# A change to a kernel

A Trainium2 kernel in Tile. Each change is traced through the code before it is run; then its result is given, and at the end why.

## The inputs

From the reference program:

~~~python
D_MODEL = 1024
BATCH = 1
SEQ = 256
DEPTH = 2
HEAD_DIM = 64
ATT_HEADS = D_MODEL // 128
ATT_WIDTH = ATT_HEADS * HEAD_DIM
DILATED_CONFIGS = ((128, 1), (512, 4), (2048, 16))
BLOCK = 128
ROPE_THETA = 10000.0
RWKV_HEAD = 64
RWKV_HEADS = D_MODEL // 128
RWKV_WIDTH = RWKV_HEADS * RWKV_HEAD
DECAY_LORA = 64
AAA_LORA = 64
GATE_LORA = 128
RWKV_COLS = 3 * RWKV_WIDTH + DECAY_LORA + AAA_LORA + GATE_LORA
GMLP_CHUNK = 128
GMLP_GROUPS = 8
GMLP_WIDTH = D_MODEL // 2
GMLP_GROUP_DIM = GMLP_WIDTH // GMLP_GROUPS
N_BRANCH = 3
IN_COLS = 3 * ATT_WIDTH + RWKV_COLS + 2 * GMLP_WIDTH + N_BRANCH * D_MODEL
D_FF = 2816
CONV_WIDTH = 3
RMS_EPS = 1e-6
LN_EPS = 1e-5
GN_EPS = 64e-5
N_HEADS = 8
KV_HEADS = 2
GROUP = N_HEADS // KV_HEADS
Q_DIM = N_HEADS * HEAD_DIM
KV_DIM = KV_HEADS * HEAD_DIM
WINDOW = 128
NUM_BUCKETS = 32
MAX_DISTANCE = 128
CONV_DIM = 512
CONV_WIDTH_2 = 31
N_BRANCHES = 2
GATE_DIM = N_BRANCHES * D_MODEL
PLE_DIM = 256
NEG_INF = -1e9
def setup_inputs(seed=0):
    out = dict(first_inputs(seed))
    for name, value in second_inputs(seed + 1).items():
        if name != "x":
            out[name + "_2"] = value
    return out
def setup_inputs(seed=0):
    import zlib
    import numpy as np
    out = dict(_drawn_inputs(seed))
    spreads = {}
    factors = {'norm_mix': 3.244,
     'rwkv_w_up': 8.0,
     'rwkv_a0': 8.0,
     'rwkv_k_k': 6.893,
     'rwkv_k_a': 5.451,
     'rwkv_gn_w': 8.0,
     'rwkv_gn_b': 8.0,
     'gmlp_ln_g': 8.0,
     'gmlp_ln_b': 8.0,
     'gmlp_b_s': 6.561,
     'ffn_conv_b': 8.0,
     'rel_bias_2': 8.0,
     'norm_ffn1_2': 5.476,
     'norm_mix_2': 6.201,
     'q_norm_2': 8.0,
     'k_norm_2': 8.0,
     'sink_2': 8.0,
     'conv_b_2': 12.279,
     'conv_ln_g_2': 20.535,
     'conv_ln_b_2': 20.197,
     'norm_ffn2_2': 6.141,
     'norm_pe_2': 64.0}
    for name, (base, spread) in spreads.items():
        noise = np.random.default_rng([zlib.crc32(name.encode()), seed]).standard_normal(out[name].shape)
        drawn = base * np.exp(spread * noise) if base else spread * noise
        out[name] = __import__('jax').numpy.asarray(drawn.astype(out[name].dtype))
    for name, factor in factors.items():
        out[name] = (out[name] * factor).astype(out[name].dtype)
    return out
~~~

## The kernel

This version passes the check below. Parts that the changes do not touch are left out, as marked.

~~~python
from contextlib import ExitStack
import math
import numpy as np
import concourse.bass as bass
import concourse.tile as tile
from concourse import mybir
F32 = mybir.dt.float32
F32R = mybir.dt.float32r
AF = mybir.ActivationFunctionType
ALU = mybir.AluOpType
AX = mybir.AxisListType
PSUM = bass.MemoryType.PSUM
DRAM = bass.MemoryType.DRAM
MUL, ADD, SUB, MAX = ALU.mult, ALU.add, ALU.subtract, ALU.max
S = 256
D = 1024
NF = 22
DEPTH = 2
NT = 511
C1 = -0.5 * math.exp(-0.5)
ADA_EVERY = 0.65
PTAPS = 8
FILL = ((0, 1), ())
PBANKS = (4, 2, 2)
PACE = (0.4, 1.4)
VA = {}
VB = {}
def _cols(table, spec):
    at = 0
    for name, n in spec:
        table[name] = at
        at += n
    return at
NVA = _cols(VA, [("norm_mix", 8), ("norm_ffn", 8), ("mu", 14), ("w0", 4), ("a0", 4), ("k_k", 4), ("k_a", 4),
                 ("r_k", 4), ("gn_w", 4), ("gn_b", 4), ("cw0", 22), ("cw1", 22), ("cw2", 22), ("cb", 22), ("ada", 48), ("ln_g", 4), ("ln_b", 4)])
NVB = _cols(VB, [("norm_ffn1", 8), ("norm_mix", 8), ("norm_ffn2", 8), ("norm_pe", 8), ("qn", 4), ("kn", 1),
                 ("cw", 124), ("cb", 4), ("lg", 4), ("lb", 4)])
CA = {}
NCA = _cols(CA, [("ident", 128), ("blk", 128), ("blk2", 2), ("smask", 128), ("lev", 384), ("eye", 64), ("scan", 256),
                 ("cos", 256), ("sin", 256), ("lnc", 384), ("causal", 128)])
class K:
    def __init__(self, tc, ctx, ins):
        self.tc, self.nc, self.ins = tc, tc.nc, ins
        E = ctx.enter_context
        self.const = E(tc.tile_pool(name="const", bufs=1))
        self.xp = E(tc.tile_pool(name="xp", bufs=9))
        self.hp = E(tc.tile_pool(name="hp", bufs=17))
        self.wk = E(tc.tile_pool(name="wk", bufs=5))
        self.pm = E(tc.tile_pool(name="pm", bufs=PBANKS[0], space=PSUM))
        self.pa = E(tc.tile_pool(name="pa", bufs=PBANKS[1], space=PSUM))
        self.pr = E(tc.tile_pool(name="pr", bufs=PBANKS[2], space=PSUM))
        self.dr = E(tc.tile_pool(name="dr", bufs=1, space=DRAM))
        self.n = 0
        self.bg = []
        self.pj = {}
        self.due = 0.0
        self.wps = []
        self.turn = {"raw": 0, "split": 0}
        nc = self.nc
        self.ones = self.const.tile([128, 128], F32, name="ones")
        nc.vector.memset(self.ones, 1.0 / D)
        self.cols = {}
        self.ca = self.const.tile([128, NCA], F32, name="ca")
    def load_ident(self):
        self.nc.sync.dma_start(self.ca[:, :128], self.ins["ca"][:, :128])
    def load_consts(self):
        m = CA["cos"]
        self.nc.sync.dma_start(self.ca[:, 128:m], self.ins["ca"][:, 128:m])
        self.nc.sync.dma_start(self.ca[:, m:], self.ins["ca"][:, m:])
    def c(self, name, n):
        return self.ca[:, CA[name]:CA[name] + n]
    def k(self, value):
        if value not in self.cols:
            t = self.const.tile([128, 1], F32, name=f"k{len(self.cols)}")
            self.nc.vector.memset(t, value)
            self.cols[value] = t
        return self.cols[value]
    def nm(self, p="t"):
        self.n += 1
        return f"{p}{self.n}"
    def x1(self):
        return self.xp.tile([128, S], F32, tag="x", name=self.nm("x"))
    def tmp(self, n=512):
        if n <= S:
            return self.wk.tile([128, S], F32, tag="t1", name=self.nm("t"), bufs=8)[:, :n]
        return self.wk.tile([128, 512], F32, tag="t2", name=self.nm("t"), bufs=4)[:, :n]
    def h1(self):
        return self.hp.tile([128, S], F32, tag="h", name=self.nm("h"))
    def ps(self):
        return self.pm.tile([128, 512], F32, tag="mm", name=self.nm("ps"))
    def rec(self):
        return self.pr.tile([128, 512], F32, tag="rec", name=self.nm("rec"))
    def aux(self):
        return self.pa.tile([128, 512], F32, tag="aux", name=self.nm("aux"))
    def ring(self, kind):
        pools = [(p, n) for p, nr, ns in self.wps for n in [nr if kind == "raw" else ns] if n]
        order = [(p, n) for r in range(max(n for _, n in pools)) for p, n in pools if r < n]
        i = self.turn[kind]
        self.turn[kind] += 1
        return order[i % len(order)]
    def wload(self, src, n):
        nc = self.nc
        step = 1024 if n % 1024 == 0 else 768
        parts = []
        for a in range(0, n, step):
            m = min(n - a, step)
            p, b = self.ring("raw")
            raw = p.tile([128, 1024], F32, tag="raw", bufs=b, name=self.nm("raw"))
            nc.sync.dma_start(raw[:, :m], src[:, a:a + m])
            p, b = self.ring("split")
            hi = p.tile([128, 1024], F32R, tag="hi", bufs=b, name=self.nm("hi"))
            lo = p.tile([128, 1024], F32R, tag="lo", bufs=b, name=self.nm("lo"))
            nc.scalar.copy(hi[:, :m], raw[:, :m])
            nc.vector.tensor_tensor(lo[:, :m], raw[:, :m], hi[:, :m], SUB)
            parts.append((hi, lo))
        self.tick()
        def get(c, w=128):
            i, o = c // step, c % step
            return parts[i][0][:, o:o + w], parts[i][1][:, o:o + w]
        return get
    def tick(self, step=ADA_EVERY):
        self.due += step
        while self.due >= 1:
            self.due -= 1
            if self.bg:
                self.bg.pop(0)()
    def weights(self, pool, raw, split):
        self.wps.append((pool, raw, split))
    def mm3(self, ps, w, x, first, last):
        mm = self.nc.tensor.matmul
        mm(ps, w[0], x[0], start=first, stop=False)
        mm(ps, w[0], x[1], start=False, stop=False)
        mm(ps, w[1], x[0], start=False, stop=last)
    def fpair(self, w, x, kt, cols, ps=None):
        ps = self.ps() if ps is None else ps
        for i, c in enumerate(cols):
            for k in range(kt):
                self.mm3(ps[:, i * S:(i + 1) * S], w(c + k * 128), x[k], k == 0, k == kt - 1)
        return ps
    def fmulti(self, ws, x, kt, cols):
        ps = [[self.ps()[:, :S], self.aux()[:, :S]] for _ in ws]
        for k in range(kt):
            for w, p in zip(ws, ps):
                for i, c in enumerate(cols):
                    self.mm3(p[i], w(c + k * 128), x[k], k == 0, k == kt - 1)
        return ps
    def tpair(self, w, x, tt):
        ps = self.ps()
        mm = self.nc.tensor.matmul
        sl = slice(tt * 128, tt * 128 + 128)
        for k in range(8):
            h, l = w(k * 256, 256)
            mm(ps[:, :256], x[k][0][:, sl], h, start=k == 0, stop=False)
            mm(ps[:, :256], x[k][1][:, sl], h, start=False, stop=False)
            mm(ps[:, :256], x[k][0][:, sl], l, start=False, stop=k == 7)
        return ps
    def split(self, src, scale=None, pool=None, tag="h", **kw):
        nc = self.nc
        pool = pool or self.hp
        h = pool.tile([128, S], F32R, tag=tag, name=self.nm("h"), **kw)
        l = pool.tile([128, S], F32R, tag=tag, name=self.nm("l"), **kw)
        if scale is None:
            nc.scalar.copy(h, src)
            nc.vector.tensor_tensor(l, src, h, SUB)
        else:
            nc.scalar.activation(h, src, AF.Copy, scale=scale)
            nc.vector.scalar_tensor_tensor(l, src, scale, h, MUL, SUB)
        return h, l
    def mean_sq(self, x, scale=None, tail=False):
        nc = self.nc
        acc, last = None, None
        for k in range(8):
            sq = self.tmp(S)
            if scale is None:
                nc.scalar.square(sq, x[k])
            else:
                nc.scalar.activation(sq, x[k], AF.Square, scale=scale[:, k:k + 1])
            if k == 7 and tail:
                last = sq
                break
            if acc is not None:
                nc.vector.tensor_tensor(sq, acc, sq, ADD)
            acc = sq
        ps = self.aux()
        parts = [acc] if last is None else [acc, last]
        for t in range(2):
            for i, a in enumerate(parts):
                nc.tensor.matmul(ps[:, t:t + 1], a[:, t * 128:t * 128 + 128], self.ones[:, 0:1], start=i == 0, stop=i == len(parts) - 1)
        return ps[:, :2]
    def rms(self, x, spread=True, tail=False, both=False):
        r = self.inv_rms(self.mean_sq(x, None, tail))
        b = self.spread(r, spread)
        return (r, b) if both else b
    def inv_rms(self, ms):
        nc = self.nc
        r = self.wk.tile([128, 4], F32, tag="st", name=self.nm("rc"), bufs=4)[:, :2]
        nc.scalar.activation(r, ms, AF.Sqrt, bias=self.k(1e-6))
        nc.vector.reciprocal(r, r)
        return r
    def spread(self, r, copy=True):
        nc = self.nc
        ps = self.aux()
        for t in range(2):
            nc.tensor.matmul(ps[:, t * 128:t * 128 + 128], r[:, t:t + 1].to_broadcast([128, 128]), self.c("ident", 128), start=True, stop=True)
        if not copy:
            return ps[:, :S]
        o = self.wk.tile([128, S], F32, tag="rstd", name=self.nm("r"), bufs=2)
        nc.scalar.copy(o, ps[:, :S])
        return o
    def headsum(self, sq, n, ps=None):
        nc = self.nc
        ps = self.aux() if ps is None else ps
        for i in range(n):
            for t in range(2):
                o = (i * 2 + t) * 2
                nc.tensor.matmul(ps[:, o:o + 2], sq[:, i * S + t * 128:i * S + t * 128 + 128], self.c("blk2", 2), start=True, stop=True)
        return ps[:, :n * 4]
    def headback(self, r, i, ps):
        nc = self.nc
        for t in range(2):
            o = (i * 2 + t) * 2
            nc.tensor.matmul(ps[:, t * 128:t * 128 + 128], r[:, o * 64:o * 64 + 128], self.c("ident", 128), start=True, stop=True)
    def headrstd(self, sq, n, scale, eps, ps=None):
# ... lines 224 to 226 left out
        v = self.wk.tile([128, 20], F32, tag="hr", name=self.nm("hv"), bufs=8)[:, :m]
        nc.vector.tensor_scalar(v, ps, scale, eps, MUL, ADD)
        r = self.wk.tile([128, 20], F32, tag="hr", name=self.nm("hr"), bufs=8)[:, :m]
        nc.scalar.sqrt(r, v)
        nc.vector.reciprocal(r, r)
        u = self.wk.tile([128, 20], F32, tag="hr", name=self.nm("hu"), bufs=8)[:, :m]
# ... lines 233 to 235 left out
        w = self.tmp(m * 64)
        nc.vector.tensor_tensor(v3(w, m), r.unsqueeze(2).to_broadcast([128, m, 64]), u.unsqueeze(2).to_broadcast([128, m, 64]), MUL)
        return w
class Order:
    def __init__(self, pace):
        self.pace = pace
        self.now = 0.0
        self.live = []
        self.done = set()
    def add(self, name, gen, delay=0.5):
        self.live.append([self.now + delay, len(self.live), name, gen])
    def _step(self, e):
        try:
            e[0] = max(e[0], self.now - 2.0) + self.pace * next(e[3])
        except StopIteration:
            self.live.remove(e)
            self.done.add(e[2])
    def advance(self, dt):
        self.now += dt
        while self.live:
            e = min(self.live, key=lambda q: q[0])
            if e[0] > self.now:
                break
            self._step(e)
    def finish(self, *names):
        while not all(n in self.done for n in names):
            e = min(self.live, key=lambda q: q[0])
            self.now = max(self.now, e[0])
            self._step(e)
def v3(t, a):
    return t.rearrange("p (a b) -> p a b", a=a)
def ada_task(G, l, f, mods, cact):
    def run():
        nc = G.nc
        p, b = G.ring("raw")
        raw = p.tile([128, D], F32, tag="raw", bufs=b, name=G.nm("raw"))
        nc.sync.dma_start(raw, G.ins["w_ada"][l, f // 2, :, (f % 2) * D:(f % 2) * D + D])
        nc.vector.scalar_tensor_tensor(raw, raw, 1.0, cact, MUL, MUL, accum_out=mods[f // 8][:, f % 8:f % 8 + 1])
    return run
class LayerA:
    def __init__(self, G, l, pool, cact, first=None, late=None):
        nc = G.nc
        self.G, self.l = G, l
        self.pool = p = pool
        self.vec = p.tile([128, NVA], F32, tag="vec", name=G.nm("vec"))
        nc.sync.dma_start(self.vec, G.ins["va"][l])
        self.mods = [p.tile([128, 8], F32, tag=f"mod{i}", name=G.nm("mod")) for i in range(6)]
        self.lora = p.tile([128, 512], F32, tag="lora", name=G.nm("lora"), bufs=1)
        self.gup = p.tile([128, 512], F32, tag="gup", name=G.nm("gup"), bufs=1)
        if first is None:
            self.load_small()
        else:
            for n, j in enumerate((0, 4, 1, 5, 2, 6, 3, 7)):
                if n == 6:
                    late()
                raw = first.tile([128, 2, D], F32, tag="ada", bufs=8, name=G.nm("raw"))
                nc.sync.dma_start(raw, v3(G.ins["w_ada"][l, j], 2))
                for h in range(2):
                    f = 2 * j + h
                    nc.vector.scalar_tensor_tensor(raw[:, h, :], raw[:, h, :], 1.0, cact, MUL, MUL, accum_out=self.mods[f // 8][:, f % 8:f % 8 + 1])
        G.bg += [ada_task(G, l, f, self.mods, cact) for f in range(0 if first is None else 16, 48)]
    def load_small(self):
        G = self.G
        G.nc.sync.dma_start(self.lora, G.ins["lora"][self.l])
        G.nc.sync.dma_start(self.gup, G.ins["g_up"][self.l])
    def col(self, name, i=0):
        return self.vec[:, VA[name] + i:VA[name] + i + 1]
    def cols(self, name, n):
        return self.vec[:, VA[name]:VA[name] + n]
def mod_cols(G, L, i, norm):
    nc = G.nc
    sh = L.pool.tile([128, 8], F32, tag=f"sh{i}", name=G.nm("sh"))
    a = L.pool.tile([128, 8], F32, tag=f"am{i}", name=G.nm("am"))
    at = VA["ada"] + 24 * i
    for k in range(0, 8, 2):
        c = slice(k, k + 2)
        nc.vector.tensor_tensor(sh[:, c], L.mods[3 * i][:, c], L.vec[:, at + k:at + k + 2], ADD)
        nc.vector.tensor_tensor(a[:, c], L.mods[3 * i + 1][:, c], L.vec[:, at + 8 + k:at + 10 + k], ADD)
        nc.vector.scalar_tensor_tensor(a[:, c], a[:, c], 1.0, L.vec[:, VA[norm] + k:VA[norm] + k + 2], ADD, MUL)
    return a, sh
def gate_cols(G, L, i, factor):
    nc = G.nc
    g = L.pool.tile([128, 8], F32, tag=f"gt{i}", name=G.nm("gt"))
    nc.vector.tensor_tensor(g, L.mods[3 * i + 2], L.vec[:, VA["ada"] + 24 * i + 16:VA["ada"] + 24 * i + 24], ADD)
    if factor != 1.0:
        nc.vector.tensor_scalar(g, g, factor, None, MUL)
    return g
def modulated(G, x, a, sh):
    nc = G.nc
    r = G.rms(x, False, True)
    out = []
    for k in range(8):
        t = G.tmp(S)
        nc.vector.tensor_tensor(t, x[k], r, MUL)
        nc.scalar.activation(t, t, AF.Identity, scale=a[:, k:k + 1], bias=sh[:, k:k + 1])
        out.append(G.split(t))
    return out
def halves(ps):
    return ps if isinstance(ps, list) else [ps[:, :S], ps[:, S:]]
def shifted(G, L, ps, ids, mp, tag, bufs):
    nc = G.nc
    z = mp.tile([128, 2, S], F32, tag=tag, name=G.nm("z"), bufs=bufs)
    for i, f in enumerate(ids):
        p = halves(ps)[i]
        nc.scalar.activation(z[:, i, :], p, AF.Copy, scale=L.omm[:, f:f + 1])
        nc.vector.scalar_tensor_tensor(z[:, i, 1:], p[:, :S - 1], L.col("mu", f), z[:, i, 1:], MUL, ADD)
    return z
BUFS = dict(P=1, iP=1, kkn=1, kp=1, BK=1, AR=2, bv=2, uv=8, SA=1, SR=2, BT=2, AT=2, Q=4, R=2, X=2, Y=2, W=2, ST=3, y=2)
def rwkv_pair(G, L, mp, p, zk, zr, zv, zwa, tw, sg, out, O):
    while p and f"inv{p - 1}" not in O.done:
        yield 0.5
    nc = G.nc
# ... lines 348 to 353 left out
    def big(tag, shape):
        return mp.tile([128] + shape, F32, tag=tag, name=G.nm(tag), bufs=BUFS[tag])
    def ch(t):
        return t.rearrange("p (c j) -> p c j", j=64)
# ... lines 358 to 380 left out
    rin = G.wk.tile([128, 20], F32, tag="hr", name=G.nm("rin"), bufs=8)[:, :4]
# ... lines 382 to 384 left out
    rw = G.tmp(S)
    nc.vector.tensor_copy(v3(rw, 4), rin.unsqueeze(2).to_broadcast([128, 4, 64]))
    yield 0.8
    ps = G.rec()
# ... lines 389 to 398 left out
    BK = big("BK", [2, 4, 64])
# ... lines 400 to 402 left out
    AR = big("AR", [4, 2, 64])
# ... lines 404 to 406 left out
    Pe = G.wk.tile([128, 4], F32, tag="Pe", name=G.nm("Pe"), bufs=2)
# ... lines 408 to 417 left out
    UV = [big("uv", [128]) for _ in range(4)]
# ... lines 419 to 425 left out
    def stack(c):
        return BK[:, c // 2, 2 * (c % 2):2 * (c % 2) + 2, :]
    SA, SR = big("SA", [2, 4, 64]), big("SR", [2, 4, 64])
    for h in range(2):
# ... lines 430 to 435 left out
        for i, o in enumerate((SA, SR)):
            tt(o[:, h, :, :], p4[:, :, i, :], G.c("smask", 128)[:, 64 * i:64 * i + 64].unsqueeze(1).to_broadcast([128, 4, 64]), MUL)
    BT = big("BT", [4, 128])
    ps = G.rec()
# ... lines 440 to 443 left out
    WV = big("W", [2, 128])
    ps = G.rec()
    for c in range(4):
        bu, bw = (64, 0) if c % 2 == 0 else (0, 64)
        for h in range(2):
            o = (c // 2) * 128 + 64 * h
# ... lines 450 to 452 left out
    AT = big("AT", [4, 64])
# ... lines 454 to 456 left out
    def lev(m):
        return G.ca[:, CA["lev"] + 64 * m:CA["lev"] + 64 * m + 64].unsqueeze(1).to_broadcast([128, 4, 64])
    yield 0.6
    Q = big("Q", [4, 64])
    tt(Q, AT, lev(0), MUL)
    tt(Q, Q, G.c("eye", 64).unsqueeze(1).to_broadcast([128, 4, 64]), ADD)
    for m in range(1, 6):
        yield 0.7
        R = big("R", [4, 64])
        nc.vector.transpose(R.rearrange("p a b -> p (a b)"), Q.rearrange("p a b -> p (a b)"))
        X = big("X", [4, 64])
# ... lines 468 to 474 left out
        Y = big("Y", [S])
# ... lines 476 to 484 left out
        Q = nQ
# ... lines 486 to 489 left out
    ST = None
    for c in range(4):
        bu = 64 if c % 2 == 0 else 0
        U = UV[c]
        Wc = WV[bu:bu + 64, c // 2, :]
        if ST is not None:
            for h in range(2):
                bs = 64 * h
# ... lines 498 to 509 left out
        if c < 3:
# ... lines 511 to 515 left out
            nST = big("ST", [64])
            if ST is None:
                ts(nST, pss[:, :64], Pe[:, c:c + 1], None, MUL)
            else:
                tt(nST, pss[:, :64], ST, ADD)
                ts(nST, nST, Pe[:, c:c + 1], None, MUL)
        psy = G.rec()
        for h in range(2):
            bs = 64 * h
            o = psy[bs:bs + 64, 0:64]
            mm(o, U[:, bs:bs + 64], SR[:, h, c, :], start=True, stop=ST is None)
            if ST is not None:
                mm(o, ST[bs:bs + 64, :], AR[bs:bs + 64, c, 1, :], start=False, stop=True)
        yield 0.4
        nc.scalar.copy(y[:, c * 64:c * 64 + 64], psy[:, :64])
        if c < 3:
            ST = nST
# ... lines 533 to 549 left out
    o = mp.tile([128, S], F32, tag="yr", name=G.nm("yr"), bufs=4)
    stt(o, y, L.col("gn_b", p), ps[:, :S], ADD, MUL)
    out[p] = o
def rope(G, mp, ps):
    nc = G.nc
    tt = nc.vector.tensor_tensor
    rot = G.tmp()
    for q, s in ((0, 32), (32, 0), (64, 96), (96, 64)):
        nc.scalar.copy(rot[q:q + 32, :], ps[s:s + 32, :])
    qk = mp.tile([128, 512], F32, tag="qk", name=G.nm("qk"), bufs=2)
    tt(v3(qk, 2), v3(ps, 2), G.c("cos", S).unsqueeze(1).to_broadcast([128, 2, S]), MUL)
    tt(v3(rot, 2), v3(rot, 2), G.c("sin", S).unsqueeze(1).to_broadcast([128, 2, S]), MUL)
    tt(qk, qk, rot, ADD)
    return qk
def attention_a(G, mp, qk, V, pair, out, O):
    while pair >= 2 and f"t{pair - 2}" not in O.done:
        yield 0.5
    nc = G.nc
# ... lines 568 to 571 left out
    for hh in range(2):
# ... lines 573 to 579 left out
        st = G.wk.tile([128, 4], F32, tag="st", name=G.nm("st"), bufs=4)
# ... lines 581 to 611 left out
def mix_a(G, L, x, l, mp, pre, dbg=None):
# ... lines 613 to 620 left out
    L.omm = L.pool.tile([128, 14], F32, tag="omm", name=G.nm("omm"))
    nc.vector.tensor_scalar(L.omm, L.cols("mu", 14), -1.0, 1.0, MUL, ADD)
    L.half = L.pool.tile([128, 16], F32, tag="halfc", name=G.nm("halfc"))
    L.w0h, L.a0h, L.kah, L.okah = (L.half[:, 4 * i:4 * i + 4] for i in range(4))
# ... lines 625 to 628 left out
    L.lnb = L.pool.tile([128, 4], F32, tag="lnb", name=G.nm("lnb"))
    nc.vector.tensor_scalar(L.lnb, L.cols("ln_b", 4), float(D), None, MUL)
    L.rkblk = []
    for p in range(4):
        t = mp.tile([128, 128], F32, tag=f"rkb{p}", name=G.nm("rkb"))
        nc.vector.tensor_scalar(t, G.c("blk", 128), 64.0, L.col("r_k", p), MUL, MUL)
        L.rkblk.append(t)
    def pair(i):
        return G.fpair(G.wload(w_in[l, i], 2048), h, 8, (0, 1024))
    O = Order(PACE[0])
    cost = 5.2
    first = G.fmulti(pre or [G.wload(w_in[l, i], 2048) for i in (12, 6)], h, 8, (0, 1024))
    zg = shifted(G, L, first[0], (12, 13), mp, "zg", 1)
    zwa, zgg = zg[:, 0, :], zg[:, 1, :]
    tw = zwa
# ... lines 644 to 649 left out
    V = [mp.tile([128, 512], F32, tag="V", name=G.nm("V"), bufs=2) for _ in range(2)]
    gv = []
    gu = []
    def z_kr(p):
        zkr[p] = shifted(G, L, pair(6 + p) if p else first[1], (4 + p, p), mp, "zkr", 3)
        O.advance(cost)
    def z_v(j):
        z = shifted(G, L, first[2] if j == 0 and len(first) > 2 else pair(10 + j), (8 + 2 * j, 9 + 2 * j), mp, "zv", 1)
        zv[2 * j], zv[2 * j + 1] = z[:, 0, :], z[:, 1, :]
        O.advance(cost)
    def start(p):
        O.add(f"r{p}", rwkv_pair(G, L, mp, p, zkr[p][:, 0, :], zkr[p][:, 1, :], zv[p], zwa, tw, sg, yr, O), 1.0)
    def values(i):
        w = G.wload(w_in[l, 4 + i], 2048)
        for t in range(2):
            ps = G.tpair(w, h, t)
            nc.scalar.copy(V[t][:, i * 256:i * 256 + 256], ps[:, :256])
            O.advance(cost / 2)
    def heads(i):
        qk = rope(G, mp, pair(i))
        O.add(f"a{i}", attention_a(G, mp, qk, V, i, ya, O), 2.5)
        O.advance(cost)
    def gmlp_v():
        gv.extend(mp.tile([128, 512], F32, tag="V", name=G.nm("gv"), bufs=2) for _ in range(2))
        for i in range(2):
            w = G.wload(w_in[l, 15 + i], 2048)
            for t in range(2):
                ps = G.tpair(w, h, t)
                act(gv[t][:, i * 256:i * 256 + 256], ps[:, :256], AF.Gelu_apprx_tanh)
                O.advance(cost / 2)
    def gmlp_u(i):
        u = mp.tile([128, 2, S], F32, tag="qk", name=G.nm("gu"), bufs=2)
        act(u, v3(pair(13 + i), 2), AF.Gelu_apprx_tanh)
        gu.append(u)
        O.advance(cost)
    def gmlp_bias():
        tt(ws, ws, G.c("causal", 128).unsqueeze(1).to_broadcast([128, 8, 128]), MUL)
        yield 1.5
        for p in range(4):
            ps = G.aux()
            for g in range(2):
                mm(ps[:, g * 128:g * 128 + 128], G.ones, ws[:, 2 * p + g, :], start=True, stop=True)
            yield 0.7
            for g in range(2):
                o = bsp[64 * g:64 * g + 64, p, :]
                stt(o, ps[64 * g:64 * g + 64, g * 128:g * 128 + 128], L.lnb[64 * g:64 * g + 64, p:p + 1], o, MUL, ADD)
    def gmlp_norm(t):
        st = G.wk.tile([128, 6], F32, tag="bn", name=G.nm("bn"), bufs=2)
        nc.vector.bn_stats(st, gv[t])
        ag = G.wk.tile([128, 4], F32, tag="ag", name=G.nm("ag"), bufs=2)
        nc.vector.bn_aggr(ag[:, 0:2], st)
        yield 1.0
        act(ag[:, 2:3], ag[:, 1:2], AF.Sqrt, bias=G.k(1e-5))
        yield 0.5
        nc.vector.reciprocal(ag[:, 2:3], ag[:, 2:3])
        nc.vector.tensor_scalar(gv[t], gv[t], ag[:, 0:1], ag[:, 2:3], SUB, MUL)
    def gmlp_out():
        for p in range(4):
            ps = G.aux()
            for t in range(2):
                for g in range(2):
                    mm(ps[64 * g:64 * g + 64, t * 128:t * 128 + 128], gv[t][:, (2 * p + g) * 64:(2 * p + g) * 64 + 64],
                       ws[:, 2 * p + g, :], start=True, stop=True)
            yield 0.8
            s = G.tmp(S)
            stt(v3(s, 2), v3(ps[:, :S], 2), L.col("ln_g", p), bsp[:, p, :].unsqueeze(1).to_broadcast([128, 2, 128]), MUL, ADD)
            tt(s, s, gu[p // 2][:, p % 2, :], MUL)
            yg[p] = G.split(s, pool=mp, tag="ys", bufs=9)
    merged = [None] * 4
    def gates(n):
        out = []
        for dp in range(4):
            g = mp.tile([128, 512], F32, tag="gate", name=G.nm("gate"), bufs=4)
            act(g, pair(17 + 4 * n + dp), AF.Tanh, scale=0.5)
            out.append(g)
            O.advance(cost)
        return out
    def branch(n, y, gate):
        for dp in range(4):
            if dp % 2 == 0:
                w = G.wload(G.ins["w_branch"][l, n, dp // 2], 2048)
            ps = G.fpair(w, y, 4, ((dp % 2) * 1024, (dp % 2) * 1024 + 512))
            if merged[dp] is None:
                merged[dp] = mp.tile([128, 512], F32, tag="mg", name=G.nm("mg"), bufs=4)
                stt(merged[dp], gate[dp], 1.0, ps, ADD, MUL)
            else:
                stt(gate[dp], gate[dp], 1.0, ps, ADD, MUL)
                tt(merged[dp], merged[dp], gate[dp], ADD)
            O.advance(cost / 2)
# ... lines 739 to 748 left out
    ws = mp.tile([128, 8, 128], F32, tag="ws", name=G.nm("ws"), bufs=1)
    nc.sync.dma_start(ws, G.ins["w_s"][l])
    bsp = mp.tile([128, 4, 128], F32, tag="bsp", name=G.nm("bsp"), bufs=1)
    for g in range(8):
        nc.sync.dma_start(bsp[64 * (g % 2):64 * (g % 2) + 64, g // 2, :], G.ins["b_s"][l, g:g + 1, :].to_broadcast([64, 128]))
    heads(0)
    z_kr(3)
# ... lines 756 to 777 left out
    for dp in range(4):
        for i in range(2):
            ms.append(G.split(merged[dp][:, i * S:(i + 1) * S]))
    gt = gate_cols(G, L, 0, 0.5)
    out = []
    for dp in range(4):
        w = G.wload(G.ins["w_out"][l, dp], 2048)
        for i in range(2):
            ps = G.ps()
            G.fpair(w, ms, 8, (1024 * i,), ps)
            o = G.x1()
            stt(o, ps[:, :S], gt[:, 2 * dp + i:2 * dp + i + 1], x[2 * dp + i], MUL, ADD)
            out.append(o)
    if dbg:
        dbg(locals())
    return out
def down(G, s, w_out, evac):
    out = []
    for d in range(8):
        ps = G.ps()
        for c in range(2):
            w = G.wload(w_out[d, c], 11 * 128)
            for k in range(11):
                G.mm3(ps[:, :S], w(k * 128), s[c * 11 + k], c + k == 0, c == 1 and k == 10)
        o = G.x1()
        evac(d, o, ps[:, :S])
        out.append(o)
    return out
def ffn_a(G, L, x, l, mp):
    nc = G.nc
    stt = nc.vector.scalar_tensor_tensor
    am, sh = mod_cols(G, L, 1, "norm_ffn")
    if l in FILL[1]:
        project(G, l, mp)
    h = modulated(G, x, am, sh)
    if l in FILL[0]:
        project(G, l, mp)
    s = []
    first = G.fmulti([G.wload(G.ins["ffn_up"][l, f], 2048) for f in range(2)], h, 8, (0, 1024))
    for f in range(NF):
        ps = first[f] if f < 2 else G.fpair(G.wload(G.ins["ffn_up"][l, f], 2048), h, 8, (0, 1024))
        a, g = halves(ps)
        t = G.tmp(S)
        nc.scalar.activation(t, a, AF.Identity, scale=L.col("cw2", f), bias=L.col("cb", f))
        stt(t[:, 1:], a[:, :S - 1], L.col("cw1", f), t[:, 1:], MUL, ADD)
        stt(t[:, 2:], a[:, :S - 2], L.col("cw0", f), t[:, 2:], MUL, ADD)
        nc.scalar.activation(t, t, AF.Gelu_apprx_tanh)
        nc.vector.tensor_tensor(t, t, g, MUL)
        s.append(G.split(t, pool=mp, tag="s", bufs=46))
    gt = gate_cols(G, L, 1, 1.0)
    return down(G, s, G.ins["ffn_down"][l], lambda d, o, ps: stt(o, ps, gt[:, d:d + 1], x[d], MUL, ADD))
class LayerB:
    def __init__(self, G, l, pool):
        nc = G.nc
        self.vec = pool.tile([128, NVB], F32, tag="vecb", name=G.nm("vec"))
        nc.sync.dma_start(self.vec, G.ins["vb"][l])
        self.sink = pool.tile([128, 8], F32, tag="sink", name=G.nm("sink"))
        nc.sync.dma_start(self.sink, G.ins["sink"][l].to_broadcast([128, 8]))
    def col(self, name, i=0):
        return self.vec[:, VB[name] + i:VB[name] + i + 1]
def norm_b(G, L, x, norm):
    xs = [G.split(x[k], L.col(norm, k)) for k in range(8)]
    return xs, G.rms(x)
def ffn_b(G, xs, r, x, w_in, w_out, mp):
    nc = G.nc
    rb = r.unsqueeze(1).to_broadcast([128, 2, S])
    s = []
    for f in range(NF):
        ps = G.fpair(G.wload(w_in[f], 2048), xs, 8, (0, 1024))
        gu = G.tmp()
        nc.vector.tensor_tensor(v3(gu, 2), v3(ps, 2), rb, MUL)
        sg = G.tmp(S)
        nc.scalar.activation(sg, gu[:, :S], AF.Silu)
        nc.vector.tensor_tensor(sg, sg, gu[:, S:], MUL)
        s.append(G.split(sg, pool=mp, tag="s", bufs=46))
    return down(G, s, w_out, lambda d, o, ps: nc.vector.scalar_tensor_tensor(o, ps, 0.5, x[d], MUL, ADD))
def bias_rows(G, pool):
    nc = G.nc
    oh = pool.tile([33, 512], F32, tag="oh", name="onehot")
    nc.sync.dma_start(oh, G.ins["onehot"])
    rel = pool.tile([33, 8], F32, tag="rel", name="rel")
    nc.vector.memset(rel, -1e9)
    nc.sync.dma_start(rel[0:32, :], G.ins["rel_bias"])
    sk = G.dr.tile([8, 128, 512], F32, name="skew")
    ps = G.aux()
    nc.tensor.matmul(ps[0:8, :], rel, oh, start=True, stop=True)
    t = pool.tile([8, 512], F32, tag="ohb", name="ohb")
    nc.scalar.copy(t, ps[0:8, :])
    nc.sync.dma_start(sk, t.unsqueeze(1).to_broadcast([8, 128, 512]))
    return sk
def bias_table(G, pool, sk):
    bias = pool.tile([128, 8, 2, 256], F32, tag="bias", name="bias")
    for q in range(2):
        src = bass.AP(tensor=sk.tensor, offset=sk.offset + 127 + (128 if q == 0 else 0), ap=[[511, 128], [128 * 512, 8], [1, 256]])
        G.nc.sync.dma_start(bias[:, :, q, :], src)
    return bias
def attention_b(G, mp, qn, kn, V, bias, sink, j, out, O):
    while j >= 2 and f"t{j - 2}" not in O.done:
        yield 0.5
    nc = G.nc
    mm = nc.tensor.matmul
    tt = nc.vector.tensor_tensor
    act = nc.scalar.activation
    ident = G.c("ident", 128)
    scs, pts = [], []
    for kv in range(2):
        bs = 64 * kv
        h = 4 * kv + j
        sp = G.aux()
        for q in range(2):
            mm(sp[:, q * S:(q + 1) * S], qn[bs:bs + 64, q * 128:q * 128 + 128], kn[bs:bs + 64, :], start=True, stop=True)
        yield 0.6
        sc = mp.tile([128, 512], F32, tag="sc", name=G.nm("sc"), bufs=4)
        nc.vector.scalar_tensor_tensor(sc, sp, 0.125, bias[:, h, :, :].rearrange("p a b -> p (a b)"), MUL, ADD)
        st = G.wk.tile([128, 8], F32, tag="stb", name=G.nm("st"), bufs=4)
        nc.vector.tensor_reduce(st[:, 0:2], v3(sc, 2), AX.X, MAX)
# ... lines 894 to 905 left out
    for sc, st in scs:
# ... lines 907 to 911 left out
        pt = mp.tile([128, 512], F32, tag="pt", name=G.nm("pt"), bufs=2)
# ... lines 913 to 923 left out
def mix_b(G, L, x, l, mp, bias, dbg=None):
# ... lines 925 to 930 left out
    O = Order(PACE[1])
    cost = 5.2
    xs = [G.split(x[k], L.col("norm_mix", k)) for k in range(8)]
    rc, r = G.rms(x, both=True)
    rb = r.unsqueeze(1).to_broadcast([128, 2, S])
    cwh = L.pool.tile([128, 124], F32, tag="cwh", name=G.nm("cwh"))
    nc.vector.tensor_scalar(cwh, L.vec[:, VB["cw"]:VB["cw"] + 124], 0.5, None, MUL)
    lh = L.pool.tile([128, 8], F32, tag="lh", name=G.nm("lh"))
    nc.vector.tensor_scalar(lh, L.vec[:, VB["lg"]:VB["lg"] + 8], 0.5, None, MUL)
    def pair(i):
        return G.fpair(G.wload(G.ins["w_in_2"][l, i], 2048), xs, 8, (0, 1024))
    r4 = mp.tile([128, 8], F32, tag="r4", name=G.nm("r4"))
    nc.vector.tensor_copy(v3(r4[:, 0:4], 2), rc.unsqueeze(2).to_broadcast([128, 2, 2]))
    tt(r4[:, 4:8], r4[:, 0:4], r4[:, 0:4], MUL)
    def headnorm(sq, n):
# ... lines 946 to 948 left out
        v, w, u = (G.wk.tile([128, 20], F32, tag="hr", name=G.nm("hv"), bufs=8)[:, :m] for _ in range(3))
        tt(v3(v, n), v3(ps, n), r4[:, 4:8].unsqueeze(1).to_broadcast([128, n, 4]), MUL)
        nc.vector.tensor_scalar(v, v, 1.0 / 64, 1e-6, MUL, ADD)
        nc.scalar.sqrt(w, v)
# ... lines 953 to 956 left out
        nc.vector.tensor_scalar(u, u, -0.5, 1.5, MUL, ADD)
        tt(v3(u, n), v3(u, n), r4[:, 0:4].unsqueeze(1).to_broadcast([128, n, 4]), MUL)
        o = G.tmp(m * 64)
        tt(v3(o, m), w.unsqueeze(2).to_broadcast([128, m, 64]), u.unsqueeze(2).to_broadcast([128, m, 64]), MUL)
        return o
    qs = []
    V = []
    ya = [None] * 4
    def heads():
        for t in range(2):
            ps = G.aux()
            nc.tensor.transpose(ps[:, :128], qs[2][:, 1, t * 128:t * 128 + 128], ident)
            v = mp.tile([128, 128], F32, tag="Vb", name=G.nm("V"), bufs=2)
            act(v, ps[:, :128], AF.Copy, scale=rc[:, t:t + 1])
            V.append(v)
        for i in (2, 0, 1):
            n = 2 if i < 2 else 1
            sq = G.tmp(n * S)
            nc.scalar.square(sq, qs[i][:, :n, :].rearrange("p a b -> p (a b)"))
# ... lines 976 to 982 left out
            for m in range(n):
                stt(qs[i][:, m, :], qs[i][:, m, :], L.col("qn", 2 * i + m) if i < 2 else L.col("kn"), ps[:, m * S:(m + 1) * S], MUL, MUL)
            if i < 2:
                for j in (2 * i, 2 * i + 1):
                    O.add(f"h{j}", attention_b(G, mp, qs[j // 2][:, j % 2, :], qs[2][:, 0, :], V, bias, L.sink, j, ya, O), 0.6 + 4.0 * (j % 2))
    for i in (2, 0, 1):
        q = mp.tile([128, 2, S], F32, tag="q", name=G.nm("q"), bufs=3)
# ... lines 990 to 996 left out
    def conv(i, t):
        act(t[:, S:], t[:, S:], AF.Tanh, scale=0.5)
        cp = mp.tile([128, S + 30], F32, tag="cp", name=G.nm("cp"), bufs=3)
# ... lines 1000 to 1006 left out
        for jj in range(PTAPS):
            d = mp.tile([128, 128], F32, tag="dg", name=G.nm("dg"), bufs=4)
# ... lines 1009 to 1011 left out
        y = mp.tile([128, S], F32, tag="cy", name=G.nm("cy"), bufs=4)
# ... lines 1013 to 1017 left out
    for i in range(4):
        t = mp.tile([128, 512], F32, tag="cvg", name=G.nm("t"), bufs=1)
# ... lines 1020 to 1023 left out
    for dp in range(8):
        g = mp.tile([128, 512], F32, tag="gateb", name=G.nm("gate"), bufs=8)
# ... lines 1026 to 1030 left out
    def norm():
# ... lines 1032 to 1043 left out
        rs = mp.tile([128, S], F32, tag="crs", name=G.nm("crs"), bufs=1)
# ... lines 1045 to 1057 left out
    for dp in range(4):
# ... lines 1059 to 1064 left out
    for dp in range(4):
        if dp % 2 == 0:
            w = G.wload(G.ins["w_mix"][l, 1, dp // 2], 2048)
        g = gates[4 + dp]
        stt(g, g, 1.0, G.fpair(w, yc, 4, ((dp % 2) * 1024, (dp % 2) * 1024 + 512)), ADD, MUL)
        tt(g, g, gates[dp], ADD)
    ms = [G.split(gates[4 + d // 2][:, (d % 2) * S:(d % 2) * S + S]) for d in range(8)]
    out = []
    for dp in range(4):
        w = G.wload(G.ins["w_o"][l, dp], 2048)
        for i in range(2):
            ps = G.ps()
            G.fpair(w, ms, 8, (1024 * i,), ps)
            o = G.x1()
            stt(o, ps[:, :S], 0.5, x[2 * dp + i], MUL, ADD)
            out.append(o)
    if dbg:
        dbg(locals())
    return out
def project(G, l, mp):
    nc = G.nc
    pt = mp.tile([128, 2, S], F32, tag="pT", name=G.nm("pT"), bufs=1)
    nc.sync.dma_start(pt, G.ins["pT"][l])
    pp = [G.split(pt[:, i, :], pool=mp, tag="pp", bufs=4) for i in range(2)]
    w = G.wload(G.ins["w_proj"][l], 2048)
    G.pj[l] = G.dr.tile([4, 128, 512], F32, name=f"proj{l}")
    for dp in range(4):
        ps = G.fpair(w, pp, 2, (dp * 512, dp * 512 + 256))
        t = mp.tile([128, 512], F32, tag="pj", name=G.nm("pj"), bufs=2)
        nc.scalar.copy(t, ps)
        nc.sync.dma_start(G.pj[l][dp], t)
def pe_b(G, L, x, l, pj, last):
    nc = G.nc
    tt = nc.vector.tensor_tensor
    stt = nc.vector.scalar_tensor_tensor
    xs = [G.split(x[k], L.col("norm_pe", k)) for k in range(8)]
    r = G.rms(x)
    rb = r.unsqueeze(1).to_broadcast([128, 2, S])
    out = []
    for dp in range(4):
        ps = G.fpair(G.wload(G.ins["w_gate"][l, dp], 2048), xs, 8, (0, 1024))
        g = G.tmp()
        tt(v3(g, 2), v3(ps, 2), rb, MUL)
        nc.scalar.activation(g, g, AF.Tanh, scale=0.5)
        stt(g, g, 1.0, pj[dp], ADD, MUL)
        for i in range(2):
            o = G.x1()
            stt(o, g[:, i * S:(i + 1) * S], 0.5, x[2 * dp + i], MUL, ADD)
            if last:
                nc.sync.dma_start(G.outs["out"][:, 2 * dp + i, :], o)
            out.append(o)
    return out
def build(tc, ins, outs, stages="AB", depth=DEPTH, dbg=None):
    with ExitStack() as ctx:
        G = K(tc, ctx, ins)
        G.outs = outs
        nc = G.nc
        G.weights(ctx.enter_context(tc.tile_pool(name="wpa", bufs=1)), 3, 4)
        x = []
        G.load_ident()
        LB = nf = sk = pre = None
        def load_x():
            for k in range(8):
                t = G.x1()
                nc.sync.dma_start(t, ins["x"][:, k, :])
                x.append(t)
        if "A" in stages:
            with tc.tile_pool(name="la", bufs=2) as lp, tc.tile_pool(name="lc", bufs=1) as lc:
                cact = lc.tile([128, D], F32, name="cact")
                pre = []
                def load_w(i):
                    pre.append(G.wload(ins["w_in"][0, i], 2048))
                with tc.tile_pool(name="st", bufs=1) as sp:
                    G.weights(sp, 3, 2)
                    crow = sp.tile([1, D], F32, name="crow")
                    nc.sync.dma_start(crow, ins["c"])
                    nc.scalar.activation(crow, crow, AF.Silu)
                    for i in range(2):
                        ps = G.aux()
                        nc.tensor.matmul(ps, G.ones[0:1, :], crow[:, i * 512:i * 512 + 512], start=True, stop=True)
                        nc.scalar.activation(cact[:, i * 512:i * 512 + 512], ps, AF.Copy, scale=float(D))
                    load_x()
                    load_w(12)
                    load_w(6)
                    L = [LayerA(G, 0, lp, cact, sp, lambda: load_w(10))]
                    G.wps.pop()
                L[0].load_small()
                G.load_consts()
                for l in range(depth):
                    with tc.tile_pool(name=f"ma{l}", bufs=1) as mp:
                        x = mix_a(G, L[l], x, l, mp, pre, dbg)
                        pre = None
                    with tc.tile_pool(name=f"fa{l}", bufs=1) as mp, tc.tile_pool(name=f"wxa{l}", bufs=1) as wx:
                        G.weights(wx, 3, 3)
                        if l + 1 < depth:
                            L.append(LayerA(G, l + 1, lp, cact))
                        if l == 0:
                            sk = bias_rows(G, mp)
                            LB = LayerB(G, 0, G.const)
                            nf = G.const.tile([128, 16], F32, name="nf")
                            nc.sync.dma_start(nf[:, :8], ins["norm_final"])
                            nc.vector.tensor_tensor(nf[:, 8:], nf[:, :8], LB.vec[:, VB["norm_ffn1"]:VB["norm_ffn1"] + 8], MUL)
                        x = ffn_a(G, L[l], x, l, mp)
                        G.wps.pop()
        else:
            load_x()
            G.load_consts()
            with tc.tile_pool(name="la", bufs=1) as lp:
                sk = bias_rows(G, lp)
            LB = LayerB(G, 0, G.const)
        if "B" not in stages:
            r = G.rms(x)
            for k in range(8):
                nc.vector.scalar_tensor_tensor(x[k], x[k], nf[:, k:k + 1], r, MUL, MUL)
                nc.sync.dma_start(outs["out"][:, k, :], x[k])
            return
        lp = ctx.enter_context(tc.tile_pool(name="lb", bufs=1))
        G.weights(ctx.enter_context(tc.tile_pool(name="wpb", bufs=1)), 3, 2)
        for l in range(depth):
            if l:
                LB = LayerB(G, l, lp)
            LB.pool = lp
            with tc.tile_pool(name=f"fb1{l}", bufs=1) as mp:
                if l == 0 and "A" in stages:
                    xs = [G.split(x[k], nf[:, 8 + k:9 + k]) for k in range(8)]
                    r1 = G.inv_rms(G.mean_sq(x))
                    m2 = G.mean_sq(x, nf)
                    t = G.wk.tile([128, 4], F32, tag="st", name=G.nm("rc"), bufs=4)
                    nc.vector.tensor_tensor(t[:, 0:2], r1, r1, MUL)
                    nc.vector.tensor_tensor(t[:, 0:2], t[:, 0:2], m2, MUL)
# ... lines 1195 to 1198 left out
                    for k in range(8):
                        nc.vector.scalar_tensor_tensor(x[k], x[k], nf[:, k:k + 1], b1, MUL, MUL)
                else:
                    xs, r = norm_b(G, LB, x, "norm_ffn1")
                if l == 0:
                    bias = bias_table(G, lp, sk)
                x = ffn_b(G, xs, r, x, ins["ffn1_in"][l], ins["ffn1_out"][l], mp)
            with tc.tile_pool(name=f"mb{l}", bufs=1) as mp:
                x = mix_b(G, LB, x, l, mp, bias, dbg)
            with tc.tile_pool(name=f"pe{l}", bufs=1) as pp:
                with tc.tile_pool(name=f"fb2{l}", bufs=1) as mp:
                    xs, r = norm_b(G, LB, x, "norm_ffn2")
                    if l not in G.pj:
                        project(G, l, mp)
                    pj = [pp.tile([128, 512], F32, tag="pj", name=G.nm("pj"), bufs=4) for _ in range(4)]
                    for dp in range(4):
                        nc.sync.dma_start(pj[dp], G.pj[l][dp])
                    x = ffn_b(G, xs, r, x, ins["ffn2_in"][l], ins["ffn2_out"][l], mp)
                x = pe_b(G, LB, x, l, pj, l == depth - 1)
def _feat(v):
    v = np.asarray(v)
    return np.swapaxes(v.reshape(v.shape[:-1] + (-1, 128)), -1, -2)
def _tok(x):
    return np.ascontiguousarray(x.T.reshape(-1, 128, x.shape[0]).transpose(1, 0, 2))
def _tiles(w):
    L, k, f = w.shape
    return w.reshape(L, k // 128, 128, f // 128, 128).transpose(0, 3, 2, 1, 4)
def _pairs(t):
    L, n, _, kt, _ = t.shape
    return np.ascontiguousarray(t.reshape(L, n // 2, 2, 128, kt, 128).transpose(0, 1, 3, 2, 4, 5)).reshape(L, n // 2, 128, -1)
def _down(w):
    L = w.shape[0]
    return np.ascontiguousarray(w.reshape(L, 2, 11, 128, 8, 128).transpose(0, 4, 1, 3, 2, 5)).reshape(L, 8, 2, 128, 1408)
def _up(w):
    t = _tiles(w)
    t = np.stack([t[:, :NF], t[:, NF:]], axis=2)
    return np.ascontiguousarray(t.transpose(0, 1, 3, 2, 4, 5)).reshape(w.shape[0], NF, 128, 2048)
def _consts():
    c = np.zeros((128, NCA), np.float32)
    def put(name, v):
        c[:, CA[name]:CA[name] + v.shape[1]] = v
# ... lines 1240 to 1262 left out
def _onehot():
    rel = np.arange(NT) - 255
    n = np.abs(rel)
    nf = np.maximum(n, 1).astype(np.float32)
    large = 8 + (np.log(nf / np.float32(8)) / np.float32(math.log(16)) * np.float32(8)).astype(np.int32)
    large = np.minimum(large, 15)
    b = np.where(rel > 0, 16, 0) + np.where(n < 8, n, large)
    b = np.where(n <= 128, b, 32)
    oh = np.zeros((33, 512), np.float32)
    oh[b, np.arange(NT)] = 1.0
    oh[32, 511] = 1.0
    return oh
def arrays(**i):
    i = {k: np.asarray(v) for k, v in i.items()}
    L = DEPTH
# ... lines 1278 to 1288 left out
    def tm(a):
        return i["w_in"][:, :, a:a + 256].reshape(L, 8, 128, 256).transpose(0, 2, 1, 3).reshape(L, 128, 2048)
# ... lines 1291 to 1325 left out
def kernel(**inputs):
    import concourse.bacc as bacc
    from concourse.bass_utils import run_bass_kernel_spmd
    nc = bacc.Bacc("TRN2", target_bir_lowering=False, num_devices=1)
    host = {f"in_{k}": np.ascontiguousarray(v) for k, v in arrays(**inputs).items()}
    ins = {k[3:]: nc.dram_tensor(k, v.shape, mybir.dt.from_np(v.dtype), kind="ExternalInput").ap() for k, v in host.items()}
    out = nc.dram_tensor("out_0", (128, 8, S), F32, kind="ExternalOutput").ap()
    with tile.TileContext(nc) as tc:
        build(tc, ins, {"out": out})
    r = run_bass_kernel_spmd(nc, [host], core_ids=[0])
    got = r.results[0]["out_0"]
    return np.ascontiguousarray(got.transpose(1, 0, 2).reshape(D, S).T).reshape(1, S, D)
~~~

## The check

Each version is built for the chip and then run in the instruction-level simulator with its race detector on. The run must end, and the outputs must be finite and agree with the reference within bounds. A version can fail by a data race, a semaphore race, a deadlock, NaN or inf, wrong values, a read of memory that it has not written, or a refusal by the build. The simulator fills memory that was never written with NaN and refuses most reads of bytes that still belong to an earlier tile. Tile gives a tile its slot at its first write; tiles of one tag take their slots in the order in which the code first writes them, while other ready work may be reordered; a deadlock over slots is found when the kernel is built.

## Change 1, to the kernel above

~~~diff
--- before.py
+++ after.py
@@ -18,7 +18,7 @@
 DEPTH = 2
 NT = 511
 C1 = -0.5 * math.exp(-0.5)
-ADA_EVERY = 0.65
+ADA_EVERY = 0.61
 PTAPS = 8
 FILL = ((0, 1), ())
 PBANKS = (4, 2, 2)
@@ -123,7 +123,10 @@
         while self.due >= 1:
             self.due -= 1
             if self.bg:
-                self.bg.pop(0)()
+                self.bg.pop(0)[1]()
+    def need(self, key):
+        while self.bg and self.bg[0][0] <= key:
+            self.bg.pop(0)[1]()
     def weights(self, pool, raw, split):
         self.wps.append((pool, raw, split))
     def mm3(self, ps, w, x, first, last):
@@ -293,7 +296,7 @@
                 for h in range(2):
                     f = 2 * j + h
                     nc.vector.scalar_tensor_tensor(raw[:, h, :], raw[:, h, :], 1.0, cact, MUL, MUL, accum_out=self.mods[f // 8][:, f % 8:f % 8 + 1])
-        G.bg += [ada_task(G, l, f, self.mods, cact) for f in range(0 if first is None else 16, 48)]
+        G.bg += [((l, f), ada_task(G, l, f, self.mods, cact)) for f in range(0 if first is None else 16, 48)]
     def load_small(self):
         G = self.G
         G.nc.sync.dma_start(self.lora, G.ins["lora"][self.l])
@@ -304,6 +307,7 @@
         return self.vec[:, VA[name]:VA[name] + n]
 def mod_cols(G, L, i, norm):
     nc = G.nc
+    G.need((L.l, 24 * i + 15))
     sh = L.pool.tile([128, 8], F32, tag=f"sh{i}", name=G.nm("sh"))
     a = L.pool.tile([128, 8], F32, tag=f"am{i}", name=G.nm("am"))
     at = VA["ada"] + 24 * i
@@ -315,6 +319,7 @@
     return a, sh
 def gate_cols(G, L, i, factor):
     nc = G.nc
+    G.need((L.l, 24 * i + 23))
     g = L.pool.tile([128, 8], F32, tag=f"gt{i}", name=G.nm("gt"))
     nc.vector.tensor_tensor(g, L.mods[3 * i + 2], L.vec[:, VA["ada"] + 24 * i + 16:VA["ada"] + 24 * i + 24], ADD)
     if factor != 1.0:
@@ -803,7 +808,7 @@
         evac(d, o, ps[:, :S])
         out.append(o)
     return out
-def ffn_a(G, L, x, l, mp):
+def ffn_a(G, L, x, l, mp, hook):
     nc = G.nc
     stt = nc.vector.scalar_tensor_tensor
     am, sh = mod_cols(G, L, 1, "norm_ffn")
@@ -815,6 +820,8 @@
     s = []
     first = G.fmulti([G.wload(G.ins["ffn_up"][l, f], 2048) for f in range(2)], h, 8, (0, 1024))
     for f in range(NF):
+        if f == 8:
+            hook()
         ps = first[f] if f < 2 else G.fpair(G.wload(G.ins["ffn_up"][l, f], 2048), h, 8, (0, 1024))
         a, g = halves(ps)
         t = G.tmp(S)
@@ -863,7 +870,7 @@
     nc.tensor.matmul(ps[0:8, :], rel, oh, start=True, stop=True)
     t = pool.tile([8, 512], F32, tag="ohb", name="ohb")
     nc.scalar.copy(t, ps[0:8, :])
-    nc.sync.dma_start(sk, t.unsqueeze(1).to_broadcast([8, 128, 512]))
+    nc.scalar.dma_start(sk, t.unsqueeze(1).to_broadcast([8, 128, 512]))
     return sk
 def bias_table(G, pool, sk):
     bias = pool.tile([128, 8, 2, 256], F32, tag="bias", name="bias")
@@ -1092,7 +1099,7 @@
         ps = G.fpair(w, pp, 2, (dp * 512, dp * 512 + 256))
         t = mp.tile([128, 512], F32, tag="pj", name=G.nm("pj"), bufs=2)
         nc.scalar.copy(t, ps)
-        nc.sync.dma_start(G.pj[l][dp], t)
+        nc.scalar.dma_start(G.pj[l][dp], t)
 def pe_b(G, L, x, l, pj, last):
     nc = G.nc
     tt = nc.vector.tensor_tensor
@@ -1158,13 +1165,16 @@
                         G.weights(wx, 3, 3)
                         if l + 1 < depth:
                             L.append(LayerA(G, l + 1, lp, cact))
-                        if l == 0:
+                        def hook():
+                            nonlocal sk, LB, nf
+                            if l > 0:
+                                return
                             sk = bias_rows(G, mp)
                             LB = LayerB(G, 0, G.const)
                             nf = G.const.tile([128, 16], F32, name="nf")
                             nc.sync.dma_start(nf[:, :8], ins["norm_final"])
                             nc.vector.tensor_tensor(nf[:, 8:], nf[:, :8], LB.vec[:, VB["norm_ffn1"]:VB["norm_ffn1"] + 8], MUL)
-                        x = ffn_a(G, L[l], x, l, mp)
+                        x = ffn_a(G, L[l], x, l, mp, hook)
                         G.wps.pop()
         else:
             load_x()
~~~

### Trace

1. Hunks in order.
 - `ADA_EVERY` goes from 0.65 to 0.61, so background adaLN tasks run at a slower rate.
 - `tick` calls `self.bg.pop(0)[1]()`, and a new `need(key)` drains the head of `G.bg` up to a key.
 - `G.bg +=` now stores `((l, f), task)`.
 - `mod_cols` calls `need((L.l, 24*i+15))` and `gate_cols` calls `need((L.l, 24*i+23))`. These touch tags `raw` and `mod0..5`.
 - `ffn_a` takes `hook` and calls it at `f == 8`.
 - `bias_rows` writes the DRAM tile `skew` from `nc.scalar`, and `project` writes `proj{l}` from `nc.scalar`.
 - `build` wraps bias rows, `LB` and `nf` in a closure. This touches tags `oh`, `rel`, `ohb`, `aux`, and const tiles `vecb`, `sink`, `nf`.

2. Rate and queue. Does a slower rate let a reader see an unwritten `mods` column? For layer 0, columns 0 to 15 are written inside `LayerA.__init__` by `accum_out=self.mods[f // 8]...`, with j over 0,4,1,5,2,6,3,7 and f = 2j+h, which covers 0..15. The queue then holds (0,16)..(0,47).
 - `mod_cols(…, 0, …)` on layer 0 asks (0,15). The head is (0,16) or later, so nothing is popped, and nothing is missing.
 - `gate_cols(0)` reads `mods[2]`, which is f 16..23, and asks (0,23). Tasks up to and including f=23 have been emitted when the read is traced.
 - `mod_cols(1)` reads `mods[3]` and `mods[4]`, f 24..39, and asks (0,39).
 - `gate_cols(1)` reads `mods[5]`, f 40..47, and asks (0,47).
 Each key is exactly the last f that the following lines read.

3. Tuple order with two layers in the queue. `L.append(LayerA(G, l + 1, lp, cact))` runs before `ffn_a` of layer 0, so the list can hold (0,38)..(0,47),(1,0)..(1,47). With key (0,39), the loop pops (0,38) and (0,39) and stops at (0,40), since (0,40) <= (0,39) is false. With key (0,47) it stops at (1,0). On layer 1, `mod_cols(0)` asks (1,15), and any leftover (0,·) would also compare lower and be drained. The list stays sorted because entries are appended in order and popped only from the head. `pop(0)[1]` matches the only printed append, and comparison never reaches the callable because `[0][0]` is the key alone.

4. Do tasks outlive their buffers? `cact` is in `lc` and `mods` in `lp`, both open through both layers. The last `gate_cols(G, L, 1, 1.0)` of layer 1 asks (1,47), which empties the queue before `down`, hence before `la` and `lc` close. Later ticks find an empty `bg`. A task picks its raw slot by `G.ring("raw")` when it runs. The pools listed then are `wpa`, plus `wx` inside the feed-forward, and `G.wps.pop()` removes `wx` as it closes. The earlier `sp` was popped before `mix_a`. This place is settled by the last key.

5. Can a burst from `need` deadlock on raw slots? Take two forced tasks at layer 0's second `mod_cols`: each does a DMA into `raw`, then one VectorE `scalar_tensor_tensor` in place. Such a task needs only `cact` and its raw slot, and ends its hold at that instruction. Older raw holders are earlier such tasks, and `wload` tiles, released by the copy and the subtraction into `hi`/`lo`. Those `hi`/`lo` slots wait on matmuls traced earlier, none of which waits on a later task. At layer 1's start up to 16 tasks can be forced, in the same chain, with no held slot awaiting a later instruction. No cycle forms. In `gate_cols` of `mix_a` the `ms` splits hold 16 of 17 `h` slots, and the task takes none of them.

6. The closure. `nonlocal sk, LB, nf` needs bindings in `build`: `LB = nf = sk = pre = None` supplies them. `l` and `mp` are read as they stand while `ffn_a` runs in the same iteration, so `mp` is the `fa0` pool. On layer 1 the hook returns at `if l > 0`. The loop reaches f=8 since NF=22, so it runs once. First readers: `nf[:, 8 + k:9 + k]`, `nf` in `mean_sq(x, nf)`, and `bias_table(G, lp, sk)`, all in stage B. `LB.vec` is read by the `nf` product inside the hook, after LayerB's DMA. In the "B"-only branch the old direct calls remain.

7. PSUM at f=8. Is an `aux` bank free? `aux` has two slots. `fmulti` takes two, `first[0][1]` and `first[1][1]`, and these are read at f=0 and f=1 (`stt` does not touch g; `tensor_tensor(t, t, g, MUL)` is the last reader). Both are finished in program order before f=8, and a Python reference in `first` is no accessor. `bias_rows` then writes `ps[0:8, :]`, 512 fp32, one 2 KiB bank, with `start=True`, and ScalarE copies only those 8 partitions. The Trainium skill's PSUM page states that a `first_mm` clear covers the whole bank in the written quadrant. No other group is open in that bank, because `fmulti` ends each of its groups in the `aux` tiles with `stop` at `k == kt - 1`.

8. Space. `oh`, `rel` and `ohb` keep their shapes in the same pool, beside `s` with 46 slots of 1 KiB. `vecb`, `sink` and `nf` stay in `const` and were already added during `fa0`. No tag or `bufs` grows, so no sum is needed.

9. Scalar-queue DMAs. Legal? The Trainium skill's DMA page names ACT as an HWDGE issuer and ties only cast and accumulate to GpSimd. Both stores are fp32 to fp32 and plain. `skew` has 8 outer rows, 128 x 512 each, so about 128 descriptors on each of 8 engines, far below 65,535.
 In `project`, `nc.scalar.copy(t, ps)` precedes the DMA on the same sequencer. Issue order alone would not make the bytes visible, but the copy and the DMA share tile `t`, so a semaphore is generated. With two `pj` slots, dp=2's copy waits for dp=0's DMA to complete. That DMA sits earlier in ACT's stream, so it is already issued.

10. Crossing queues on DRAM. `pj[dp]` loads issue from sync, reading `G.pj[l][dp]`, a slice of the DRAM tile, so the store is a tracked predecessor. `skew` is read through a hand-built `bass.AP(tensor=sk.tensor, offset=sk.offset + …)`. Was queue order the earlier protection? The DMA page says that same-queue DMAs are not ordered in completion, so the old sync-to-sync pair also needed a tracked wait, found through the shared tensor. Further, `ohb` is that DMA's source in `fa0`. Later tiles placed over its bytes must wait for the DMA's completion, two phases before the stage B read. The remaining doubt is the tracking of the hand-built pattern.

11. Left-out lines: the head of `mix_a` (613 to 620) and 739 to 777 are not shown. No printed line uses `bg` in the old form.

12. Weighing. No step reached a failure. The riskiest new access is the `skew` read on sync after a store from ACT; `tensor=sk.tensor` with the dependency tracked on that tensor closes it. Next is the `mods` read at the slower rate, closed by `G.need((L.l, 24 * i + 15))` and its partner in `gate_cols`. The forecast is that this version would pass.

Verdict before the run: it passes the check (chance of passing: 89 in 100).

### Result

The version passed the check.

## Why change 1 passed

A near version read memory that it had not written, or went out of bounds:

~~~text
RuntimeError: Attempt to read data for sbuf tensor mod28_150 (id: 35) accessed memory that's uninitialized
~~~

From that version to this one:

~~~diff
--- before.py
+++ after.py
@@ -19,5 +19,5 @@
 NT = 511
 C1 = -0.5 * math.exp(-0.5)
-ADA_EVERY = 0.6
+ADA_EVERY = 0.61
 PTAPS = 8
 FILL = ((0, 1), ())
@@ -124,5 +124,8 @@
             self.due -= 1
             if self.bg:
-                self.bg.pop(0)()
+                self.bg.pop(0)[1]()
+    def need(self, key):
+        while self.bg and self.bg[0][0] <= key:
+            self.bg.pop(0)[1]()
     def weights(self, pool, raw, split):
         self.wps.append((pool, raw, split))
@@ -294,5 +297,5 @@
                     f = 2 * j + h
                     nc.vector.scalar_tensor_tensor(raw[:, h, :], raw[:, h, :], 1.0, cact, MUL, MUL, accum_out=self.mods[f // 8][:, f % 8:f % 8 + 1])
-        G.bg += [ada_task(G, l, f, self.mods, cact) for f in range(0 if first is None else 16, 48)]
+        G.bg += [((l, f), ada_task(G, l, f, self.mods, cact)) for f in range(0 if first is None else 16, 48)]
     def load_small(self):
         G = self.G
@@ -305,4 +308,5 @@
 def mod_cols(G, L, i, norm):
     nc = G.nc
+    G.need((L.l, 24 * i + 15))
     sh = L.pool.tile([128, 8], F32, tag=f"sh{i}", name=G.nm("sh"))
     a = L.pool.tile([128, 8], F32, tag=f"am{i}", name=G.nm("am"))
@@ -316,4 +320,5 @@
 def gate_cols(G, L, i, factor):
     nc = G.nc
+    G.need((L.l, 24 * i + 23))
     g = L.pool.tile([128, 8], F32, tag=f"gt{i}", name=G.nm("gt"))
     nc.vector.tensor_tensor(g, L.mods[3 * i + 2], L.vec[:, VA["ada"] + 24 * i + 16:VA["ada"] + 24 * i + 24], ADD)
~~~

A reader of `mods` must be traced after the background tasks that write its columns. In the printed lines of the earlier kernel, tasks run only through the `tick` in `wload`, so the pace and the number of loads before the reader were all that guaranteed this.

Counting `self.nm` calls from the start of `build`, `mod24` to `mod29` are layer 0's six `mods`. So `mod28_150` is `mods[4]`, f 32 to 39, first read in `mod_cols(G, L, 1, "norm_ffn")`.

Assume `mix_a` loads every `w_in` block once (29 less the three preloaded), plus 6 branch and 4 `w_out` loads. Some of those calls are left out. That gives 36 ticks, after three with an empty list.
- Pace 0.65 starts from 0.95 and reaches 24.35: 24 tasks, exactly f 16 to 39. This protected the earlier kernel.
- Pace 0.6 starts from 0.8 and reaches 22.4: 22 tasks, ending at f=37. Columns 6 and 7 of `mods[4]` are unwritten, which fits the message.
- Pace 0.61 reaches 22.79: also 22.

On this count the new pace is not the repair. `G.need((L.l, 24 * i + 15))` drains to (0, 39), emitting the missing two before the read. The rule is the simulator's refusal of unwritten bytes, stated by the message; the order comes from the code.

The trace in hindsight. The forecast was right. Step 2 decided it: each `need` key is the last f that the following lines read. Step 3 showed that the drain stops at the right entry, and its example head (0,38) is the one the recount gives. No step that carries the argument is false. Step 11 is wrong in a detail: it says that lines 739 to 777 are not shown, but 749 to 755 among them are printed. Step 12 calls the `skew` read closed, although step 10 had left its tracking in doubt.

The trace did not count ticks, so it did not show that the drain is needed at this pace; its argument holds for any pace. The pass settles step 10's doubt about the hand-built `skew` read, in the simulator, and step 5's question of a slot deadlock, which the build answers. Step 11 set aside left-out lines; the pass gives no sign of trouble there. The chip was not run.

To carry over. When the pace of background writers changes, count the tasks emitted before each first reader, or find a drain before that reader whose key is the last column it reads.
